# A change to a kernel

A Trainium2 kernel in raw Bass. Each change is traced through the code before it is run; then its result is given, and at the end why.

## The inputs

From the reference program:

~~~python
D_MODEL = 1024
BATCH = 1
SEQ = 512
DEPTH = 4
CHUNK = 64
N_MIXERS = 3
CONV_A_WIDTH = 31
CONV_C_WIDTH = 3
SGU_BLOCK = 128
SGU_HEADS = 8
SGU_WIDTH = 2 * D_MODEL
SGU_GROUP = SGU_WIDTH // SGU_HEADS
D_FF = -(-8 * D_MODEL // (3 * 256)) * 256
D_PLE = 256
ALPHA = (2 * DEPTH) ** 0.25
BETA = (8 * DEPTH) ** -0.25
LN_EPS = 1e-5
N_A = (DEPTH + 2) // 3
N_B = (DEPTH + 1) // 3
N_C = DEPTH // 3
kernel_name = "interleaved_conv_sgu_shortconv_deepnorm_trunk"
_drawn_inputs = setup_inputs
def setup_inputs(seed: int = 0) -> dict:
    key = jax.random.key(seed)
    ks = jax.random.split(key, 32)
    f32 = jnp.float32
    def nrm(k, shape, scale):
        return jax.random.normal(k, shape, f32) * scale
    D, E = D_MODEL, SGU_WIDTH
    return {
        "x": nrm(ks[0], (BATCH, SEQ, D), 1.0),
        "p": nrm(ks[1], (DEPTH, BATCH, SEQ, D_PLE), 1.0),
        "a_w_pw1": nrm(ks[2], (N_A, D, 2 * D), D ** -0.5),
        "a_b_pw1": nrm(ks[3], (N_A, 2 * D), 0.02),
        "a_w_dw": nrm(ks[4], (N_A, CONV_A_WIDTH, D), CONV_A_WIDTH ** -0.5),
        "a_b_dw": nrm(ks[5], (N_A, D), 0.02),
        "a_ln_g": 1.0 + nrm(ks[6], (N_A, D), 0.02),
        "a_ln_b": nrm(ks[7], (N_A, D), 0.02),
        "a_w_pw2": nrm(ks[8], (N_A, D, D), BETA * D ** -0.5),
        "b_w_in": nrm(ks[9], (N_B, D, 2 * E), D ** -0.5),
        "b_b_in": nrm(ks[10], (N_B, 2 * E), 0.02),
        "b_ln_g": 1.0 + nrm(ks[11], (N_B, E), 0.02),
        "b_ln_b": nrm(ks[12], (N_B, E), 0.02),
        "b_w_s": nrm(ks[13], (N_B, SGU_HEADS, SGU_BLOCK, SGU_BLOCK), SGU_BLOCK ** -0.5),
        "b_b_s": 1.0 + nrm(ks[14], (N_B, SGU_HEADS, SGU_BLOCK), 0.02),
        "b_w_out": nrm(ks[15], (N_B, E, D), BETA * E ** -0.5),
        "c_w_in": nrm(ks[16], (N_C, D, 3 * D), D ** -0.5),
        "c_w_conv": nrm(ks[17], (N_C, CONV_C_WIDTH, D), CONV_C_WIDTH ** -0.5),
        "c_w_out": nrm(ks[18], (N_C, D, D), BETA * D ** -0.5),
        "ln1_g": 1.0 + nrm(ks[19], (DEPTH, D), 0.02),
        "ln1_b": nrm(ks[20], (DEPTH, D), 0.02),
        "ln2_g": 1.0 + nrm(ks[21], (DEPTH, D), 0.02),
        "ln2_b": nrm(ks[22], (DEPTH, D), 0.02),
        "ffn_w_gate": nrm(ks[23], (DEPTH, D, D_FF), D ** -0.5),
        "ffn_w_up": nrm(ks[24], (DEPTH, D, D_FF), D ** -0.5),
        "ffn_w_down": nrm(ks[25], (DEPTH, D_FF, D), BETA * D_FF ** -0.5),
        "ple_w_gate": nrm(ks[26], (DEPTH, D, D), D ** -0.5),
        "ple_w_proj": nrm(ks[27], (DEPTH, D_PLE, D), D_PLE ** -0.5),
        "ple_norm_g": 1.0 + nrm(ks[28], (DEPTH, D), 0.02),
    }
def setup_inputs(seed=0):
    import zlib
    import numpy as np
    out = dict(_drawn_inputs(seed))
    spreads = {}
    factors = {'a_b_pw1': 8.0,
     'a_b_dw': 8.0,
     'a_ln_g': 54.896,
     'a_ln_b': 55.532,
     'b_b_in': 8.0,
     'b_ln_g': 64.0,
     'b_ln_b': 64.0,
     'b_b_s': 64.0,
     'ple_norm_g': 3.228,
     'ln1_g': 3.374,
     'ln1_b': 3.429,
     'ln2_g': 3.327,
     'ln2_b': 3.459}
    for name, (base, spread) in spreads.items():
        noise = np.random.default_rng([zlib.crc32(name.encode()), seed]).standard_normal(out[name].shape)
        drawn = base * np.exp(spread * noise) if base else spread * noise
        out[name] = __import__('jax').numpy.asarray(drawn.astype(out[name].dtype))
    for name, factor in factors.items():
        out[name] = (out[name] * factor).astype(out[name].dtype)
    return out
~~~

## The kernel

This version passes the check below. Parts that the changes do not touch are left out, as marked.

~~~python
from contextlib import ExitStack
import concourse.bass as bass
from concourse import mybir
ALU = mybir.AluOpType
ACT = mybir.ActivationFunctionType
F32 = mybir.dt.float32
F32R = mybir.dt.float32r
P = 128
BANK = 512
D_MODEL = 1024
SEQ = 512
DEPTH = 4
CHUNK = 64
X_COLS = 256
TAPS_A = 31
TAPS_C = 3
TAPS_PE = 20
SGU_BLOCK = 128
SGU_HEADS = 8
SGU_WIDTH = 2 * D_MODEL
D_FF = 2816
D_PLE = 256
ALPHA = (2 * DEPTH) ** 0.25
EPS = 1e-5
DT = D_MODEL // P
FT = D_FF // P
ET = SGU_WIDTH // P
TT = SEQ // P
PAD = TAPS_A - 1
UK = 2
RING = 6
TILES = 4
LEAD = 4
HALF = SEQ // 2
SKEW = 4
AHEAD = RING - SKEW
class Group:
    def __init__(self, stage, index, g, unit, units, mark):
        self.stage, self.index, self.g, self.unit, self.units, self.mark = stage, index, g, unit, units, mark
    def used(self, ku):
        return self.mark + ku + 1 if ku < self.units - 1 else self.end()
    def tile(self, j):
        return self.mark + self.units - 1 + j + 1
    def end(self):
        return self.mark + self.units - 1 + TILES
class Stage:
    def __init__(self, kind, layer, k_tiles):
        self.kind, self.layer, self.k_tiles = kind, layer, k_tiles
        self.groups = []
        self.src0 = self.gate0 = self.prod0 = self.norm = self.out0 = self.stats_g = None
# ... lines 51 to 80 left out
    def norm(s):
        s.norm, s.stats_g = at["norm"], at["g"]
        at["norm"] += 1
        freed[at["g"]] = ("var_ready", at["norm"])
        at["g"] += 1
        write(s)
    def norm_halves(s):
        s.norm = at["halves"]
        at["halves"] += 1
    def write(s, tiles=DT):
        s.out0 = at["x"]
        at["x"] += tiles
# ... lines 93 to 121 left out
ROWS = [("ln1_g", DEPTH), ("ln1_b", DEPTH), ("ln2_g", DEPTH), ("ln2_b", DEPTH), ("ple_norm_g", DEPTH),
# ... lines 123 to 125 left out
N_ROWS = 0
# ... lines 127 to 129 left out
ROW_TILES = -(-N_ROWS // P)
N_ROW_DMAS = sum((ROW0[_name] + _n * DT - 1) // P - ROW0[_name] // P + 1 for _name, _n in ROWS)
def trunk(nc, ins, out):
# ... lines 133 to 137 left out
    with ctx:
        base = [nc.sbuf_base]
        def sb(name, words, dt=F32):
            at = -(-base[0] // 32) * 32
            base[0] = at + 4 * words
            return nc.alloc_sbuf_tensor_at(name, [P, words], dt, offset=at), at
        def also(name, words, dt, at):
            return nc.alloc_sbuf_tensor_at(name, [P, words], dt, offset=at)
# ... lines 146 to 148 left out
        xf, _ = sb("xf", DT * SEQ)
# ... lines 150 to 155 left out
        tmp, _ = sb("tmp", 6 * SEQ)
# ... lines 157 to 162 left out
        ones, _ = sb("ones", P)
# ... lines 164 to 166 left out
        psum = ctx.enter_context(nc.psum_tensor("psum", [P, 8 * BANK], F32))
# ... lines 168 to 170 left out
        def tiles(t, m, n=1, width=SEQ):
            return t[:, m * width:(m + n) * width]
        def tile3(t, m, n, width=SEQ):
            return tiles(t, m, n, width).rearrange("p (n s) -> p n s", n=n)
        def many(ap, n):
            return ap.rearrange("p (o w) -> p o w", o=1).broadcast_to([P, n, ap.shape[1]])
        def bank(g, j, n=1):
            b = (g % 2) * TILES + j
            return psum[:, b * BANK:(b + n) * BANK]
        def banks3(g, j, n):
            return bank(g, j, n).rearrange("p (n s) -> p n s", n=n)
        def hcol(ap, h):
            return ap[:, h * HALF:(h + 1) * HALF]
        def tile3h(t, m, n, h):
            return tile3(t, m, n)[:, :, h * HALF:(h + 1) * HALF]
        def pair_bank(g, q, h):
            return bank(g, 2 * h + q).rearrange("p (n s) -> p n s", n=2)
        def pair_banks(g, q):
            return bank(g, 0, TILES).rearrange("p (h q n s) -> p h q n s", h=2, q=2, n=2)[:, :, q]
        def half_bank(s, h, i):
            return bank(s.groups[-1].g + 1 - h, 2 * h + i)
        def by_halves(t, m):
            return tiles(t, m, 2).rearrange("p (n h s) -> p h n s", n=2, h=2)
        def gate_lo(m):
            return (h_hi, DT + m) if m < 6 else (h_lo, DT + m - 6)
        def norm_lo(s, m):
            return (a_lo, m) if s.kind == "mixer_out" else gate_lo(m)
        def col(name, vec, m=0):
            c = ROW0[name] + vec * DT + m
            return prm[:, c:c + 1]
        HL = FT
        CONV_AT = 8 * SEQ
        CW = PAD + SEQ
        conv_x = h_f32[:, CONV_AT:CONV_AT + DT * CW].rearrange("p (m s) -> p m s", m=DT)
        CONV_Y = HL + 8
        PROJ, PROJ_SQ = DT, 0
        V_BIAS, ROW_SUM, B_S, W_T, W_S = HL + 10, HL + 14, HL + 16, HL + 18, HL + 20
        def u_tile(f):
            return (8 + f, h_hi, 8 + f) if f < FT - 8 else (HL + 8 + f - (FT - 8), h_lo, 8 + f - (FT - 8))
# ... lines 210 to 213 left out
        DIAG_A = 2 * DT * SEQ // (TILES * P)
        DIAG_H = CONV_AT // SEQ + -(-DT * CW // SEQ)
        assert TAPS_PE - DIAG_A <= SEQ // P and DIAG_H + TILES <= HL
        def diag(i, k):
            at = (i * DIAG_A + k) * P
            return a_f32[:, at:at + P] if k < DIAG_A else tiles(h_f32, DIAG_H + i)[:, (k - DIAG_A) * P:(k - DIAG_A + 1) * P]
        def following(s):
            return stages[stages.index(s) + 1]
        def lo_of_unit(u):
            return lo_ready, u + 1
# ... lines 224 to 227 left out
        def slot_freed(u):
            return pe_done, used[u - RING]
        def ffn_in(layer):
            return next(s for s in stages if s.kind == "ffn_in" and s.layer == layer)
        def sem(name):
            return ctx.enter_context(nc.semaphore(name))
# ... lines 234 to 236 left out
        pe_done = sem("pe_done")
# ... lines 238 to 255 left out
        z_pair = sem("z_pair")
        sq_first = sem("sq_first")
        sq_pair = sem("sq_pair")
        first_summed = sem("first_summed")
        half_sums = sem("half_sums")
        half_stats = sem("half_stats")
# ... lines 262 to 317 left out
            def __init__(self, eng, s):
                self.eng, self.s, self.n = eng, s, 0
            def add(self, ins_):
                ins_.then_inc(self.s, 1)
                self.n += 1
            def settle(self, back=0):
                if self.n > back:
                    self.eng.wait_ge(self.s, self.n - back)
# ... lines 326 to 350 left out
            def load(u, parts):
                if u >= RING:
                    sp.wait_ge(*slot_freed(u))
                dst = raw_u[u % RING].rearrange("p (a n) -> p a n", a=UK)
                for to, view in parts:
                    sp.dma_start(dst[to], view).then_inc(raw_landed[u % RING], 16)
            def parts_of(s, grp, k0):
                rows, whole = slice(k0, k0 + UK), slice(None)
                if s.kind == "ffn_in":
                    both = [ins[name][s.layer].rearrange("(a p) n -> p a n", p=P) for name in ("ffn_w_gate", "ffn_w_up")]
                    return [((whole, whole, slice(256 * i, 256 * (i + 1))),
                             view[:, rows, 256 * grp.index:256 * (grp.index + 1)]) for i, view in enumerate(both)]
                view, columns = w_src(s)
                starts = [c + step * grp.index for c, step in columns]
                if len(starts) == 2:
                    return [((whole, whole, slice(256 * i, 256 * (i + 1))), view[:, rows, c:c + 256])
                            for i, c in enumerate(starts)]
                return [((whole, i), view[:, k0 + i, starts[0]:starts[0] + BANK]) for i in range(UK)]
            def load_x(c):
                sp.dma_start(x_in.rearrange("p (t d) -> p t d", t=TT)[:, :, c * X_COLS:(c + 1) * X_COLS],
                             ins["x"][0].rearrange("(t p) d -> p t d", p=P)[:, :, c * X_COLS:(c + 1) * X_COLS])\
                  .then_inc(x_landed[c], 16)
# ... lines 373 to 413 left out
        def _(pool):
            pool.memset(ident[:, :], 0.0).then_inc(const_ready, 1)
            pool.memset(ones[:, :], 1.0 / D_MODEL).then_inc(const_ready, 1)
            pool.wait_ge(const_ready, 1)
            pool.affine_select(out=ident[:, :], in_=ident[:, :], compare_op=ALU.not_equal, fill=1.0,
                               base=0, pattern=[[-1, P]], channel_multiplier=1).then_inc(const_ready, 1)
        @block.tensor
        def _(pe):
            pe.wait_ge(const_ready, 3)
            def turn_x(m):
                pe.wait_ge(x_landed[m * P // X_COLS], 16)
                if m >= TILES:
                    pe.wait_ge(xf_ready, m - TILES + 1)
                for t in range(TT):
                    last = pe.transpose(bank(1, m % TILES)[:, t * P:(t + 1) * P],
                                        x_in[:, t * D_MODEL + m * P:t * D_MODEL + (m + 1) * P], ident[:, :])
                last.then_inc(x_t_done, 1)
            def turn_rows():
                pe.wait_ge(row_landed, 16 * N_ROW_DMAS)
                pe.wait_ge(xf_ready, DT)
                for r in range(ROW_TILES):
                    k = min(P, N_ROWS - r * P)
                    pe.transpose(psum[:, TILES * BANK + r * P:TILES * BANK + r * P + k],
                                 h_f32[0:k, CONV_Y * SEQ + r * P:CONV_Y * SEQ + (r + 1) * P],
                                 ident[0:k, 0:k]).then_inc(prm_t_done, 1)
            def take_half(g):
                if g >= 2:
                    name, count = freed[g - 2]
                    pe.wait_ge(by_name[name], count)
                elif g == 1:
                    pe.wait_ge(prm_ready, 2)
            def operands(slot, a, j, hi, lo, by_token):
                if by_token:
                    return (*(x[:, j * P:(j + 1) * P] for x in (hi, lo)),
                            *(x[slot][:, a * BANK:(a + 1) * BANK] for x in (hi_u, lo_u)))
                return (*(x[slot][:, a * BANK + j * P:a * BANK + (j + 1) * P] for x in (hi_u, lo_u)), hi, lo)
            def unit_by_k(s, grp, ku, waits):
                slot, by_token = (grp.unit + ku) % RING, s.kind == "sgu_v"
                first = grp.unit == 0
                for a in range(UK):
# ... lines 454 to 458 left out
                    if waits:
                        pe.wait_ge(x_hi_ready, s.src0 + k + 1)
                        for j in range(TILES):
                            st_hi, st_lo, mv_hi, mv_lo = operands(slot, a, j, hi, lo, by_token)
                            st, mv = (st_hi, mv_lo) if by_token else (st_lo, mv_hi)
                            pe.matmul(bank(grp.g, j), st, mv, start=(k == 0), stop=False)
                            pe.matmul(bank(grp.g, j), st_hi, mv_hi, start=False, stop=False)
                        pe.wait_ge(x_ready, s.src0 + k + 1)
                        for j in range(TILES):
                            st_hi, st_lo, mv_hi, mv_lo = operands(slot, a, j, hi, lo, by_token)
                            st, mv = (st_lo, mv_hi) if by_token else (st_hi, mv_lo)
                            done = pe.matmul(bank(grp.g, j), st, mv, start=False, stop=False)
                        continue
                    for j in range(TILES):
                        st_hi, st_lo, mv_hi, mv_lo = operands(slot, a, j, hi, lo, by_token)
                        pe.matmul(bank(grp.g, j), st_lo, mv_hi, start=(k == 0), stop=False)
                        pe.matmul(bank(grp.g, j), st_hi, mv_lo, start=False, stop=False)
                        done = pe.matmul(bank(grp.g, j), st_hi, mv_hi, start=False, stop=False)
                done.then_inc(pe_done, 1)
            def unit_by_tile(s, grp, ku, waits):
# ... lines 479 to 482 left out
                    pe.wait_ge(x_ready, s.src0 + (ku + 1) * UK)
                for j in range(TILES):
                    for a in range(UK):
                        k = ku * UK + a
                        st_hi, st_lo, mv_hi, mv_lo = operands(slot, a, j, *source(s, k), by_token)
                        pe.matmul(bank(grp.g, j), st_lo, mv_hi, start=(k == 0), stop=False)
                        pe.matmul(bank(grp.g, j), st_hi, mv_lo, start=False, stop=False)
                        done = pe.matmul(bank(grp.g, j), st_hi, mv_hi, start=False, stop=(a == UK - 1))
                    done.then_inc(pe_done, 1)
            def source(s, k):
                if s.kind in ("conv_in", "sgu_u", "sgu_v", "short_in", "short_gate", "ffn_out"):
                    return tiles(h_hi, k), tiles(h_lo, k)
                if s.kind == "ple_gate":
                    t, m = gate_lo(k)
                    return tiles(a_hi, k), tiles(t, m)
                if s.kind == "mixer_out" and s.layer % 3 == 1:
                    hi = tiles(h_hi, k) if k < DT else tiles(h_lo, k - DT)
                    _, t, m = u_tile(k)
                    return hi, tiles(t, m)
                if s.kind == "ple_proj":
                    return tiles(pt_hi, k), tiles(pt_lo, k)
                return tiles(a_hi, k), tiles(a_lo, k)
            def centre(s):
                pe.wait_ge(ysum_ready, s.norm + 1)
                take_half(s.stats_g)
                pe.matmul(bank(s.stats_g, 0), ones_r[:, :], ysum[:, :], start=True, stop=True).then_inc(centre_done, 1)
            def stats(s):
                n = s.norm
                sum_z, sum_sq = bank(s.stats_g, 1), bank(s.stats_g, 2)
                z7 = tiles(h_f32, CONV_Y + DT - 1)
                pe.wait_ge(sums_ready, 2 * n + 1)
                pe.matmul(sum_z, ones[:, :], tiles(tmp, 5), start=True, stop=False)
                pe.wait_ge(z_ready, 5 * n + 5)
                pe.matmul(sum_z, ones[:, :], z7, start=False, stop=True).then_inc(stats_done, 1)
                pe.wait_ge(sq_ready, 5 * n + 5)
                pe.matmul(sum_sq, ones[:, :], tiles(tmp, 3), start=True, stop=False)
                pe.wait_ge(sums_ready, 2 * n + 2)
                pe.matmul(sum_sq, ones[:, :], tiles(tmp, 4), start=False, stop=True).then_inc(stats_done, 1)
            def centre_half(s, h):
                pe.wait_ge(y_ready, 2 * s.norm + h + 1)
                if s.kind == "ffn_out" and h == 0:
                    pe.wait_ge(proj_freed, 2 * s.layer + 2)
                pe.matmul(hcol(bank(s.groups[-1].g + 1, h), 0), ones_r[:, :], hcol(ysum, h),
                          start=True, stop=True).then_inc(y_centred, 1)
            def stats_half(s, h):
                e = 2 * s.norm + h
                pe.wait_ge(half_sums, 2 * e + 1)
                pe.matmul(hcol(half_bank(s, h, 0), 0), ones[:, :], hcol(tiles(tmp, 5), h), start=True, stop=True)\
                    .then_inc(half_stats, 1)
                pe.wait_ge(half_sums, 2 * e + 2)
                pe.matmul(hcol(half_bank(s, h, 1), 0), ones[:, :], hcol(tiles(tmp, 4), h), start=True, stop=True)\
                    .then_inc(half_stats, 1)
            def rms_sum(s):
                pe.wait_ge(rms_sums, s.layer + 1)
                pe.matmul(bank(s.groups[-1].g + 1, 2), ones[:, :], tiles(a_f32, PROJ_SQ), start=True, stop=True)\
                    .then_inc(rms_done, 1)
            def half_term(grp, slot, a, j, h, st, mv, start=False, stop=False):
                w = st[slot][:, a * BANK + j * P:a * BANK + (j + 1) * P]
                return pe.matmul(hcol(bank(grp.g, 2 * h + j // 2), j % 2), w, hcol(mv, h), start=start, stop=stop, skip_group_check=True)
            def half_by_k(s, grp, ku, h, normed=None, between=None):
                slot = (grp.unit + ku) % RING
                for a in range(UK):
                    k = ku * UK + a
                    hi, lo = source(s, k)
                    if normed is not None:
                        pe.wait_ge(half_hi, DT * (2 * normed.norm + h) + k + 1)
                    for j in range(TILES):
                        half_term(grp, slot, a, j, h, lo_u, hi, start=(k == 0 and j % 2 == 0))
                        half_term(grp, slot, a, j, h, hi_u, hi)
                    if normed is not None:
                        pe.wait_ge(half_lo, TILES * (2 * normed.norm + h) + k // 2 + 1)
                    for j in range(TILES):
                        done = half_term(grp, slot, a, j, h, hi_u, lo)
                    if a == 0 and between is not None:
                        between()
                return done
            def half_by_tile(s, grp, ku, h, signal, normed=None):
                slot = (grp.unit + ku) % RING
                if normed is not None:
                    pe.wait_ge(half_hi, DT * (2 * normed.norm + h) + (ku + 1) * UK)
                    pe.wait_ge(half_lo, TILES * (2 * normed.norm + h) + ku + 1)
                for j in range(TILES):
                    for a in range(UK):
                        hi, lo = source(s, ku * UK + a)
                        half_term(grp, slot, a, j, h, lo_u, hi)
                        half_term(grp, slot, a, j, h, hi_u, lo)
                        done = half_term(grp, slot, a, j, h, hi_u, hi, stop=(a == UK - 1))
                    done.then_inc(signal, 1)
            def last_group(s, grp):
                whole = grp.units - SKEW
                for ku in range(whole):
                    pe.wait_ge(*lo_of_unit(grp.unit + ku))
                    half_by_k(s, grp, ku, 0)
                    half_by_k(s, grp, ku, 1).then_inc(pe_done, 1)
                    if ku == 0:
                        centre_half(s, 0)
                        centre_half(s, 1)
# ... lines 580 to 588 left out
                for ku in range(whole, grp.units - 1):
                    half_by_k(s, grp, ku, 1, between=(lambda: stats_half(s, 0)) if ku == whole + 1 else None)\
                        .then_inc(pe_done, 1)
                half_by_tile(s, grp, grp.units - 1, 1, pe_done)
            def first_groups(s, grp, second, normed):
                take_half(grp.g)
                for ku in range(grp.units):
                    pe.wait_ge(*lo_of_unit(grp.unit + ku))
                    half_by_k(s, grp, ku, 0, normed, (lambda: stats_half(normed, 1)) if ku == 2 else None)
                take_half(second.g)
                for ku in range(AHEAD):
# ... lines 600 to 612 left out
            def embed(s):
                name, count = freed[s.groups[0].g - 1]
                pe.wait_ge(by_name[name], count)
                pe.wait_ge(p_landed, 16 * (s.layer + 1))
                for k in range(2):
                    o = bank(s.groups[0].g + 1, k)
                    for t in range(TT):
                        last = pe.transpose(o[:, t * P:(t + 1) * P],
                                            p_raw[:, t * D_PLE + k * P:t * D_PLE + (k + 1) * P], ident[:, :])
                    last.then_inc(pt_done, 1)
            def group(s, grp):
                for ku in range(grp.units):
                    pe.wait_ge(*lo_of_unit(grp.unit + ku))
                    if s.kind == "ffn_out" and grp.index == 0:
                        pe.wait_ge(hidden_ready, len(ffn_in(s.layer).groups) * s.layer + ku + 1)
                    if s.kind == "ple_proj" and grp.index == 0:
                        pe.wait_ge(pt_ready, 2 * (s.layer + 1))
                    waits = grp.index == 0 and s.kind not in ("ffn_out", "ple_proj")
                    (unit_by_tile if ku == grp.units - 1 else unit_by_k)(s, grp, ku, waits)
                    if s.kind == "ffn_out" and ku == 6:
                        embed(s)
            turn_x(0)
            turn_x(1)
            for s in stages:
                for grp in s.groups:
# ... lines 638 to 646 left out
                    if s.kind == "sgu_v" and grp.index == 0:
                        take_half(s.table_g)
                        pe.wait_ge(sgu_landed, 48)
                        for h in range(SGU_HEADS):
                            last = pe.transpose(bank(s.table_g, 0, 2)[:, h * P:(h + 1) * P],
                                                tiles(h_f32, W_S, 2)[:, h * P:(h + 1) * P], ident[:, :])
                        last.then_inc(ws_t_done, 1)
                    if s.kind == "sgu_v" and grp.index == 1:
                        pe.wait_ge(ws_t_ready, 1)
                        for i in range(2):
                            last = pe.matmul(bank(s.table_g, 2 + i), ones[:, :], tiles(h_f32, W_T + i),
                                             start=True, stop=True)
                        last.then_inc(rowsum_done, 1)
                if s.kind == "conv_in":
                    take_half(s.taps_g)
                    for i in range(TILES):
                        pe.wait_ge(prod_ready, s.prod0 + 3 + i // 2)
                        pe.wait_ge(diag_ready, TILES * (s.layer // 3) + i + 1)
                        for k in range(TAPS_PE):
                            last = pe.matmul(bank(s.taps_g, i), diag(i, k), conv_x[:, TILES + i, k:k + SEQ],
                                             start=(k == 0), stop=(k == TAPS_PE - 1))
                        last.then_inc(taps_done, 1)
                        if i == 2:
                            centre(s)
                    stats(s)
                if s.kind == "sgu_u":
                    pe.wait_ge(v_ready, TT)
                    for f in range(ET):
# ... lines 675 to 678 left out
                        for t in range(TT):
                            last = pe.matmul(bank(g, f % TILES)[:, t * P:(t + 1) * P],
                                             v[:, t, f * P:(f + 1) * P],
                                             tiles(h_f32, W_T, 2)[:, head * P:(head + 1) * P], start=True, stop=True)
                        last.then_inc(mix_done, 1)
            for half in range(2):
                g = stages[-1].groups[half].g
                pe.wait_ge(gate_ready, totals["gate"] - 2 + 2 * half)
                for m in range(TILES * half, TILES * (half + 1)):
                    pe.wait_ge(upd_ready, DT * (DEPTH - 1) + m + 1)
                    for t in range(TT):
                        last = pe.transpose(bank(g, t)[:, (m % TILES) * P:(m % TILES + 1) * P],
                                            xf[:, m * SEQ + t * P:m * SEQ + (t + 1) * P], ident[:, :])
                last.then_inc(out_t_done, 1)
        @block.scalar
        def _(act):
            own = Steps(act, act_step)
            act.wait_ge(const_ready, 3)
            def split(u):
                act.wait_ge(raw_landed[u % RING], 32 * (u // RING + 1))
                act.copy(hi_u[u % RING], raw_u[u % RING]).then_inc(hi_ready, 1)
            split_end = [0]
            def split_to(end):
                for u in range(split_end[0], min(end, totals["unit"])):
                    split(u)
                split_end[0] = max(end, split_end[0])
            act.copy(ones_r[:, :], ones[:, :]).then_inc(prm_ready, 1)
            for m in range(DT):
                if m % UK == 0:
                    split_to(m // UK + 1)
                act.wait_ge(xf_ready, m + 1)
                act.copy(tiles(h_hi, m), tiles(xf, m)).then_inc(x_hi_ready, 1)
            split_to(RING)
            act.wait_ge(prm_t_done, ROW_TILES)
            act.copy(prm[:, 0:N_ROWS], psum[:, TILES * BANK:TILES * BANK + N_ROWS]).then_inc(prm_ready, 1)
            act.wait_ge(prm_ready, 2)
            def load_sqrt():
                own.settle()
                own.add(act.activation(small[:, 120:121], ones[:, 0:1], ACT.Sqrt))
            def norm_first(s, z):
                n = s.norm
                act.wait_ge(centre_done, n + 1)
                act.activation(mean[:, :], bank(s.stats_g, 0), ACT.Copy, scale=2.0).then_inc(centre_saved, 1)
                act.wait_ge(z_ready, 5 * n + 1)
                act.activation(tiles(tmp, 0, 4), z(0, 4), ACT.Square).then_inc(sq_ready, 1)
            def embed(s, k):
                act.wait_ge(pt_done, 2 * s.layer + k + 1)
                act.copy(tiles(pt_hi, k), bank(s.groups[0].g + 1, k)).then_inc(pt_hi_ready, 1)
            def half_centre(s, h):
                act.wait_ge(y_centred, 2 * s.norm + h + 1)
                act.activation(hcol(mean, h), hcol(bank(s.groups[-1].g + 1, h), 0), ACT.Copy, scale=2.0)\
                    .then_inc(centre_kept, 1)
            def half_first_squares(s, h):
                act.wait_ge(z_centred, 2 * s.norm + h + 1)
                act.activation(tile3h(tmp, 0, 4, h), tile3h(xf, 0, 4, h), ACT.Square).then_inc(sq_first, 1)
            def half_squares(s, h):
                act.wait_ge(first_summed, 2 * s.norm + h + 1)
                for q in range(2):
                    act.wait_ge(z_pair, 4 * s.norm + 2 * h + q + 1)
                    act.activation(tile3h(tmp, 2 * q, 2, h), tile3h(xf, TILES + 2 * q, 2, h), ACT.Square)\
                        .then_inc(sq_pair, 1)
            def half_moments(s, h):
                at = hcol(half_bank(s, h, 0), 0)
                act.wait_ge(half_stats, 2 * (2 * s.norm + h) + 1)
                act.activation(hcol(var, h), at, ACT.Square).then_inc(half_mean, 1)
                act.copy(hcol(mean, h), at).then_inc(half_mean, 1)
            def half_root(s, h):
                act.wait_ge(half_var, 2 * s.norm + h + 1)
                act.activation(hcol(var, h), hcol(var, h), ACT.Sqrt).then_inc(half_std, 1)
            def half_affine_pair(s, h, q):
                e = 2 * s.norm + h
# ... lines 750 to 760 left out
            def split_more(n=1):
                split_to(split_end[0] + n)
# ... lines 763 to 780 left out
            def norm_second(s, z):
                n = s.norm
                act.wait_ge(part_summed, n + 1)
                for j in range(TILES):
                    act.wait_ge(z_ready, 5 * n + 2 + j)
                    act.activation(tiles(tmp, j), z(TILES + j, 1), ACT.Square).then_inc(sq_ready, 1)
            def norm_root(s):
                n = s.norm
                load_sqrt()
                act.wait_ge(stats_done, 2 * n + 1)
                act.activation(var[:, :], bank(s.stats_g, 1), ACT.Square).then_inc(mean_saved, 1)
                act.copy(mean[:, :], bank(s.stats_g, 1)).then_inc(mean_saved, 1)
                act.wait_ge(var_ready, n + 1)
                act.activation(var[:, :], var[:, :], ACT.Sqrt).then_inc(std_ready, 1)
            def norm_finish(s, z, func, gain, bias, vec, out_hi):
                n = s.norm
                for m in range(DT):
                    act.wait_ge(norm_ready, DT * n + m + 1)
                    affine = {"bias": col(bias, vec, m), "scale": col(gain, vec, m)}
                    act.activation(tiles(out_hi, m), z(m, 1), func, **affine).then_inc(x_hi_ready, 1)
                    act.wait_ge(x_hi_ready, s.out0 + m + 1)
                    act.activation(z(m, 1), z(m, 1), func, **affine).then_inc(affine_ready, 1)
            def hi_of(ready, count, out, tile):
                act.wait_ge(ready, count)
                act.copy(out, tile).then_inc(x_hi_ready, 1)
            def ffn_in_epilogue(s, grp):
                hidden = slice(2 * SEQ * grp.index, 2 * SEQ * (grp.index + 1))
                act.wait_ge(pe_done, grp.tile(1))
                if grp.index < 2:
                    act.activation(by_halves(tmp, 2 * (grp.g % 2)), pair_banks(grp.g, 0), ACT.Silu).then_inc(gate_ready, 1)
                else:
                    act.activation(tiles(tmp, 2 * (grp.g % 2), 2), bank(grp.g, 0, 2), ACT.Silu).then_inc(gate_ready, 1)
                act.wait_ge(prod_ready, s.prod0 + grp.index + 1)
                act.copy(h_hi[:, hidden], tiles(tmp, 4, 2)).then_inc(prod_hi, 1)
            def epilogue(s, grp):
# ... lines 816 to 818 left out
                if s.kind == "conv_in":
                    for i in range(2):
                        act.wait_ge(pe_done, grp.tile(2 + i))
                        ins_ = act.activation(tiles(tmp, 2 * (g % 2) + i), bank(g, 2 + i), ACT.Sigmoid,
                                              bias=col("a_b_pw1", 2 * (s.layer // 3) + 1, 2 * grp.index + i))
                        own.add(ins_) if i == 0 else ins_.then_inc(gate_ready, 1)
                    for k in range(TAPS_PE):
                        ins_ = act.activation(diag(grp.index, k), ident[:, :], ACT.Copy,
                                              scale=col("a_w_dw", s.layer // 3 * TAPS_A + k, TILES + grp.index))
                        own.add(ins_) if k < TAPS_PE - 1 else ins_.then_inc(diag_ready, 1)
                    if grp.index == 3:
                        y = lambda m, n: tiles(h_f32, CONV_Y + m, n)
# ... lines 831 to 835 left out
                if s.kind == "short_in":
                    act.wait_ge(pe_done, grp.tile(1))
# ... lines 838 to 842 left out
                if s.kind == "sgu_u":
                    for j in range(TILES):
                        f = TILES * grp.index + j
                        act.wait_ge(pe_done, grp.tile(j))
                        ins_ = act.activation(tiles(h_f32, u_tile(f)[0]), bank(g, j), ACT.Gelu_apprx_tanh,
                                              bias=col("b_b_in", f // DT, f % DT))
                        own.add(ins_) if j < TILES - 1 else ins_.then_inc(gelu_u, 1)
                    if grp.index == 3:
                        for f in range(ET):
# ... lines 852 to 860 left out
                if s.kind == "ple_gate":
                    if grp.index == 1:
                        act.wait_ge(upd_ready, DT * s.layer + TILES)
                    for h in range(2):
                        act.wait_ge(pe_done, grp.tile(2 * h + 1))
# ... lines 866 to 869 left out
            def proj_squares(s, i):
                act.wait_ge(proj_freed, 2 * s.layer + i + 1)
                act.activation(tiles(a_f32, PROJ_SQ + TILES * i, 4), tiles(a_f32, PROJ + TILES * i, 4), ACT.Square)\
                    .then_inc(proj_sq, 1)
            def mixer_out(s):
                first, last = s.groups
                split_to(first.unit + first.units + LEAD)
                for h in range(2):
                    half_centre(s, h)
                    half_first_squares(s, h)
                split_to(last.unit + last.units + AHEAD)
                last_group(s)
            def ffn_out_first(s):
                grp = s.groups[0]
                split_to(grp.unit + 9)
                embed(s, 0)
                embed(s, 1)
                split_to(grp.unit + grp.units + LEAD)
            def ple_proj(s):
                for i in range(2):
                    proj_squares(s, i)
                    split_more()
            def ffn_out_last(s):
                grp = s.groups[0]
                for h in range(2):
                    half_centre(s, h)
                for h in range(2):
                    half_first_squares(s, h)
                split_more(4)
                load_sqrt()
                act.wait_ge(rms_var, s.layer + 1)
                act.activation(var[:, :], var[:, :], ACT.Sqrt).then_inc(rms_std, 1)
                split_to(grp.unit + grp.units + AHEAD)
                last_group(s)
# ... lines 904 to 920 left out
        def _(dve):
            own = Steps(dve, dve_step)
            def lo_of(ready, count, out_lo, x, out_hi):
                dve.wait_ge(ready, count)
                dve.tensor_tensor(out_lo, x, out_hi.bitcast(F32), ALU.subtract).then_inc(x_ready, 1)
            lo_end = [0]
            def weight_lo(u):
                dve.wait_ge(hi_ready, u + 1)
                dve.tensor_tensor(lo_u[u % RING], raw_u[u % RING], hi_u[u % RING].bitcast(F32), ALU.subtract)\
                   .then_inc(lo_ready, 1)
            def lo_to(end):
                for u in range(lo_end[0], min(end, totals["unit"])):
                    weight_lo(u)
                lo_end[0] = max(end, lo_end[0])
            def lo_more(n=1):
                lo_to(lo_end[0] + n)
            for m in range(0, DT, UK):
                for i in range(m, m + UK):
                    dve.wait_ge(x_t_done, i + 1)
                    dve.tensor_copy(tiles(xf, i), bank(1, i % TILES)).then_inc(xf_ready, 1)
                lo_to(m // UK + 1)
                for i in range(m, m + UK):
                    dve.wait_ge(xf_ready, i + 1)
                    lo_of(x_hi_ready, i + 1, tiles(h_lo, i), tiles(xf, i), tiles(h_hi, i))
            lo_to(RING)
            dve.wait_ge(prm_ready, 2)
            def three(ap, n):
                return ap.rearrange("p (n s) -> p n s", n=n)
            def norm_centre_sum(z):
                own.settle()
                own.add(dve.tensor_tensor(tiles(tmp, 4, 2), z(0, 2), z(2, 2), ALU.add))
                own.settle()
                dve.tensor_tensor(ysum[:, :], tiles(tmp, 4), tiles(tmp, 5), ALU.add).then_inc(ysum_ready, 1)
            def norm_sums(s, z):
                n = s.norm
                dve.wait_ge(z_ready, 5 * n + 1)
                own.add(dve.tensor_tensor(tiles(tmp, 4, 2), z(0, 2), z(2, 2), ALU.add))
                own.settle()
                own.add(dve.tensor_tensor(tiles(tmp, 5), tiles(tmp, 4), tiles(tmp, 5), ALU.add))
                dve.wait_ge(sq_ready, 5 * n + 1)
                own.add(dve.tensor_tensor(tiles(tmp, 0, 2), tiles(tmp, 0, 2), tiles(tmp, 2, 2), ALU.add))
                own.settle()
                dve.tensor_tensor(tiles(tmp, 4), tiles(tmp, 0), tiles(tmp, 1), ALU.add).then_inc(part_summed, 1)
            def norm_last(s, z, g, complete):
                n = s.norm
                sum_z, sum_sq = tiles(tmp, 5), tiles(tmp, 4)
                dve.wait_ge(part_summed, n + 1)
                own.settle()
                def add(total, what, done=None):
                    own.settle()
                    ins_ = dve.tensor_tensor(total, total, what, ALU.add)
                    own.add(ins_) if done is None else ins_.then_inc(done, 1)
                for j in range(TILES):
                    dve.wait_ge(*complete(j))
                    dve.tensor_tensor(z(TILES + j, 1), bank(g, j), z(TILES + j, 1), ALU.add).then_inc(z_ready, 1)
                    if j >= 1:
                        dve.wait_ge(z_ready, 5 * n + 1 + j)
                        add(sum_z, z(TILES + j - 1, 1), sums_ready if j == 3 else None)
                    if j >= 2:
                        dve.wait_ge(sq_ready, 5 * n + j)
                        add(sum_sq, tiles(tmp, j - 2))
                dve.wait_ge(sq_ready, 5 * n + 4)
                add(sum_sq, tiles(tmp, 2), sums_ready)
            def norm_root(s, z):
                n = s.norm
                dve.wait_ge(mean_saved, 2 * n + 2)
                own.add(dve.tensor_tensor(z(0, 1), z(0, 1), mean[:, :], ALU.subtract))
                dve.wait_ge(stats_done, 2 * n + 2)
                dve.scalar_tensor_tensor(var[:, :], bank(s.stats_g, 2), EPS, var[:, :], ALU.add, ALU.subtract)\
                   .then_inc(var_ready, 1)
                own.add(dve.tensor_tensor(z(1, 1), z(1, 1), mean[:, :], ALU.subtract))
                dve.wait_ge(std_ready, n + 1)
                own.add(dve.reciprocal(rstd[:, :], var[:, :]))
            def norm_finish(s, z, out_hi, out_lo):
                n = s.norm
                for m in range(DT + 1):
                    if m < DT:
                        if m >= 2:
                            own.add(dve.tensor_tensor(z(m, 1), z(m, 1), mean[:, :], ALU.subtract))
                        own.settle()
                        dve.tensor_tensor(z(m, 1), z(m, 1), rstd[:, :], ALU.mult).then_inc(norm_ready, 1)
                    if m >= 1:
                        lo_of(affine_ready, DT * n + m, tiles(out_lo, m - 1), z(m - 1, 1), tiles(out_hi, m - 1))
            def last_enter(s, grp):
                for q in range(2):
                    dve.wait_ge(pe_done, grp.tile(2 * q + 1))
                    z = tiles(xf, 2 * q, 2)
                    own.add(dve.scalar_tensor_tensor(z, z, ALPHA, bank(grp.g, 2 * q, 2), ALU.mult, ALU.add))
                own.settle()
                for h in range(2):
                    own.add(dve.tensor_tensor(tile3h(tmp, 4, 2, h), tile3h(xf, 0, 2, h), tile3h(xf, 2, 2, h), ALU.add))
                    own.settle()
                    dve.tensor_tensor(hcol(ysum, h), hcol(tiles(tmp, 4), h), hcol(tiles(tmp, 5), h), ALU.add)\
                       .then_inc(y_ready, 1)
            def half_centre(s, h):
                dve.wait_ge(centre_kept, 2 * s.norm + h + 1)
                z = tile3h(xf, 0, 4, h)
                dve.tensor_tensor(z, z, many(hcol(mean, h), 4), ALU.subtract).then_inc(z_centred, 1)
                z = tile3h(xf, 4, 4, h)
                own.add(dve.scalar_tensor_tensor(z, z, ALPHA, many(hcol(mean, h), 4), ALU.mult, ALU.subtract))
            def half_first_sums(s, h):
                dve.wait_ge(z_centred, 2 * s.norm + h + 1)
                own.add(dve.tensor_tensor(tile3h(tmp, 4, 2, h), tile3h(xf, 0, 2, h), tile3h(xf, 2, 2, h), ALU.add))
                own.settle()
                t4, t5 = hcol(tiles(tmp, 4), h), hcol(tiles(tmp, 5), h)
                own.add(dve.tensor_tensor(t5, t4, t5, ALU.add))
                dve.wait_ge(sq_first, 2 * s.norm + h + 1)
                own.add(dve.tensor_tensor(tile3h(tmp, 0, 2, h), tile3h(tmp, 0, 2, h), tile3h(tmp, 2, 2, h), ALU.add))
                own.settle()
                dve.tensor_tensor(t4, hcol(tiles(tmp, 0), h), hcol(tiles(tmp, 1), h), ALU.add)\
                   .then_inc(first_summed, 1)
            def half_evict(s, grp, h):
                own.settle()
                for q in range(2):
                    if h == 0:
                        dve.wait_ge(half_done, TILES * s.norm + 2 * q + 2)
                    else:
                        dve.wait_ge(pe_done, grp.tile(2 * q + 1))
                    z = tile3h(xf, TILES + 2 * q, 2, h)
                    dve.tensor_tensor(z, pair_bank(grp.g, q, h), z, ALU.add).then_inc(z_pair, 1)
            def half_sums_of(s, h):
                n = s.norm
                t4, t5 = hcol(tiles(tmp, 4), h), hcol(tiles(tmp, 5), h)
                dve.wait_ge(first_summed, 2 * n + h + 1)
                for j in range(TILES):
                    dve.wait_ge(z_pair, 4 * n + 2 * h + j // 2 + 1)
                    own.settle()
                    ins_ = dve.tensor_tensor(t5, t5, hcol(tiles(xf, TILES + j), h), ALU.add)
                    own.add(ins_) if j < 3 else ins_.then_inc(half_sums, 1)
                dve.wait_ge(sq_pair, 4 * n + 2 * h + 2)
                own.add(dve.tensor_tensor(tile3h(tmp, 0, 2, h), tile3h(tmp, 0, 2, h), tile3h(tmp, 2, 2, h), ALU.add))
                own.settle()
                own.add(dve.tensor_tensor(t4, t4, hcol(tiles(tmp, 0), h), ALU.add))
                own.settle()
                dve.tensor_tensor(t4, t4, hcol(tiles(tmp, 1), h), ALU.add).then_inc(half_sums, 1)
            def half_less_mean(s, h, q):
                z = tile3h(xf, 2 * q, 2, h)
                own.add(dve.tensor_tensor(z, z, many(hcol(mean, h), 2), ALU.subtract))
            def half_root(s, h):
                e = 2 * s.norm + h
                dve.wait_ge(half_mean, 2 * e + 2)
                half_less_mean(s, h, 0)
                dve.wait_ge(half_stats, 2 * e + 2)
                dve.scalar_tensor_tensor(hcol(var, h), hcol(half_bank(s, h, 1), 0), EPS, hcol(var, h),
                                         ALU.add, ALU.subtract).then_inc(half_var, 1)
                half_less_mean(s, h, 1)
                dve.wait_ge(half_std, e + 1)
                own.add(dve.reciprocal(hcol(rstd, h), hcol(var, h)))
            def half_scale(s, h, q):
                if q >= 2:
                    half_less_mean(s, h, q)
                own.settle()
                z = tile3h(xf, 2 * q, 2, h)
                dve.tensor_tensor(z, z, many(hcol(rstd, h), 2), ALU.mult).then_inc(half_norm, 1)
            def half_lo_pair(s, h, q):
                dve.wait_ge(half_affine, DT * (2 * s.norm + h) + 2 * q + 2)
                t, m = norm_lo(s, 2 * q)
                dve.tensor_tensor(tile3h(t, m, 2, h), tile3h(xf, 2 * q, 2, h), tile3h(a_hi.bitcast(F32), 2 * q, 2, h),
                                  ALU.subtract).then_inc(half_lo, 1)
            def last_finish(s, grp):
                half_evict(s, grp, 0)
                half_sums_of(s, 0)
                if s.kind == "mixer_out" and grp.units == SKEW:
                    half_first_sums(s, 1)
                half_root(s, 0)
                half_scale(s, 0, 0)
                half_scale(s, 0, 1)
                half_lo_pair(s, 0, 0)
                lo_more()
                half_scale(s, 0, 2)
# ... lines 1091 to 1105 left out
            def mixer_out(s):
                first, last = s.groups
                lo_to(last.unit + LEAD - 1)
                last_enter(s, first)
                lo_to(last.unit + LEAD)
                half_centre(s, 0)
                half_first_sums(s, 0)
                half_centre(s, 1)
                if last.units > SKEW:
                    half_first_sums(s, 1)
                lo_to(last.unit + last.units + AHEAD)
                last_finish(s, last)
            def ffn_out_first(s):
                grp = s.groups[0]
                lo_to(grp.unit + 9)
                embed(s, 0)
                embed(s, 1)
                lo_to(grp.unit + grp.units + LEAD - 1)
                last_enter(s, grp)
                lo_more()
            def ple_proj(s):
                for i in range(2):
                    proj_out(s, i)
                    lo_more()
            def ffn_out_last(s):
                grp = s.groups[0]
                for h in range(2):
                    half_centre(s, h)
                    half_first_sums(s, h)
                lo_more()
                rms_sum(s)
                lo_more(3)
                rms_scale(s)
                lo_to(grp.unit + grp.units + AHEAD)
                last_finish(s, grp)
            def rms_sum(s):
                sq = PROJ_SQ
                dve.wait_ge(proj_sq, 2 * s.layer + 2)
                own.add(dve.tensor_tensor(tiles(a_f32, sq, 4), tiles(a_f32, sq, 4), tiles(a_f32, sq + 4, 4), ALU.add))
                own.settle()
                own.add(dve.tensor_tensor(tiles(a_f32, sq, 2), tiles(a_f32, sq, 2), tiles(a_f32, sq + 2, 2), ALU.add))
                own.settle()
                dve.tensor_tensor(tiles(a_f32, sq), tiles(a_f32, sq), tiles(a_f32, sq + 1), ALU.add).then_inc(rms_sums, 1)
            def rms_scale(s):
                dve.wait_ge(rms_done, s.layer + 1)
                dve.tensor_scalar(var[:, :], bank(s.groups[-1].g + 1, 2), EPS, None, ALU.add).then_inc(rms_var, 1)
                dve.wait_ge(rms_std, s.layer + 1)
                own.add(dve.reciprocal(rstd[:, :], var[:, :]))
                own.settle()
                pr = three(tiles(a_f32, PROJ, DT), DT)
                own.add(dve.tensor_tensor(pr, pr, many(rstd[:, :], DT), ALU.mult))
                own.settle()
            def embed(s, k):
                dve.wait_ge(pt_hi_ready, 2 * s.layer + k + 1)
                dve.tensor_tensor(tiles(pt_lo, k), bank(s.groups[0].g + 1, k), tiles(pt_hi, k).bitcast(F32), ALU.subtract)\
                   .then_inc(pt_ready, 1)
            def proj_out(s, i):
                dve.wait_ge(pe_done, s.groups[i].end())
                dve.tensor_copy(tiles(a_f32, PROJ + TILES * i, 4), bank(s.groups[i].g, 0, 4)).then_inc(proj_freed, 1)
            def convolve(s, m0, w_name, w0, first, end, taps, bias, fresh=True, lo_end_at=0):
                for k in range(first, end):
                    if k > first and (k - first) % 3 == 0:
                        lo_to(min(lo_end[0] + 1, lo_end_at))
                    for m in (m0, m0 + 1):
# ... lines 1170 to 1175 left out
                        elif k == first and fresh:
                            own.add(dve.tensor_scalar(y, x, w, None, ALU.mult))
                        else:
                            own.add(dve.scalar_tensor_tensor(y, x, w, y, ALU.mult, ALU.add))
            def gated_input(s, grp):
                gate = tiles(tmp, 2 * (grp.g % 2), 2)
                dve.wait_ge(gate_ready, s.gate0 + grp.index + 1)
                for i in range(2):
                    m = 2 * grp.index + i
                    ins_ = dve.scalar_tensor_tensor(conv_x[:, m, PAD:PAD + SEQ], bank(grp.g, i),
                                                    col("a_b_pw1", 2 * (s.layer // 3), m), tiles(gate, i),
                                                    ALU.add, ALU.mult)
                    own.add(ins_) if i == 0 else ins_.then_inc(prod_ready, 1)
                dve.wait_ge(prod_ready, s.prod0 + grp.index + 1)
            def ffn_in_epilogue(s, grp):
# ... lines 1191 to 1196 left out
                dve.wait_ge(pe_done, grp.tile(3))
# ... lines 1198 to 1206 left out
            def epilogue(s, grp):
# ... lines 1208 to 1287 left out
                if s.kind == "ple_gate":
                    for j in range(TILES + 1):
                        m = TILES * grp.index + j
                        if j < TILES:
# ... lines 1292 to 1295 left out
                            own.settle()
                            dve.tensor_tensor(tiles(xf, m), tiles(xf, m), tiles(tmp, j), ALU.add).then_inc(upd_ready, 1)
                        if j >= 1 and s.layer < DEPTH - 1:
                            lo_of(x_hi_ready, s.out0 + m, tiles(h_lo, m - 1), tiles(xf, m - 1), tiles(h_hi, m - 1))
# ... lines 1300 to 1320 left out
            def shift_of(f):
                return tiles(h_f32, V_BIAS, 4)[:, f * P:(f + 1) * P]
# ... lines 1323 to 1356 left out
_INS = ["x", "p", "a_w_pw1", "a_b_pw1", "a_w_dw", "a_b_dw", "a_ln_g", "a_ln_b", "a_w_pw2",
# ... lines 1358 to 1360 left out
def kernel(**inputs):
# ... lines 1362 to 1366 left out
    for name in _INS:
        a = _np.ascontiguousarray(inputs[name])
        arrays[f"in_{name}_dram"] = a
        ins[name] = nc.dram_tensor(f"in_{name}_dram", a.shape, mybir.dt.from_np(a.dtype), kind="ExternalInput").ap()
    out = nc.dram_tensor("out_0_dram", (1, SEQ, D_MODEL), F32, kind="ExternalOutput").ap()
# ... lines 1372 to 1375 left out
~~~

## The check

Each version is built for the chip and then run in the instruction-level simulator with its race detector on. The run must end, and the outputs must be finite and agree with the reference within bounds. A version can fail by a data race, a semaphore race, a deadlock, NaN or inf, wrong values, a read of memory that it has not written, or a refusal by the build. The simulator fills memory that was never written with NaN and refuses most reads of bytes that still belong to an earlier tile.

## Change 1, to the kernel above

~~~diff
--- before.py
+++ after.py
@@ -525,13 +525,18 @@
                 pe.matmul(hcol(bank(s.groups[-1].g + 1, h), 0), ones_r[:, :], hcol(ysum, h),
                           start=True, stop=True).then_inc(y_centred, 1)
             def stats_half(s, h):
-                e = 2 * s.norm + h
-                pe.wait_ge(half_sums, 2 * e + 1)
-                pe.matmul(hcol(half_bank(s, h, 0), 0), ones[:, :], hcol(tiles(tmp, 5), h), start=True, stop=True)\
-                    .then_inc(half_stats, 1)
-                pe.wait_ge(half_sums, 2 * e + 2)
-                pe.matmul(hcol(half_bank(s, h, 1), 0), ones[:, :], hcol(tiles(tmp, 4), h), start=True, stop=True)\
-                    .then_inc(half_stats, 1)
+                sum_z, sum_sq = hcol(half_bank(s, h, 0), 0), hcol(half_bank(s, h, 1), 0)
+                if h == 0:
+                    pe.wait_ge(half_sums, 3 * s.norm + 1)
+                else:
+                    pe.wait_ge(first_summed, 2 * s.norm + 2)
+                last = pe.matmul(sum_z, ones[:, :], hcol(tiles(tmp, 5), h), start=True, stop=(h == 0))
+                for j in range(TILES if h == 1 else 0):
+                    pe.wait_ge(z_pair, 4 * s.norm + 2 * h + j // 2 + 1)
+                    last = pe.matmul(sum_z, ones[:, :], hcol(tiles(xf, TILES + j), h), start=False, stop=(j == TILES - 1))
+                last.then_inc(half_stats, 1)
+                pe.wait_ge(half_sums, 3 * s.norm + h + 2)
+                pe.matmul(sum_sq, ones[:, :], hcol(tiles(tmp, 4), h), start=True, stop=True).then_inc(half_stats, 1)
             def rms_sum(s):
                 pe.wait_ge(rms_sums, s.layer + 1)
                 pe.matmul(bank(s.groups[-1].g + 1, 2), ones[:, :], tiles(a_f32, PROJ_SQ), start=True, stop=True)\
@@ -1042,7 +1047,7 @@
                 n = s.norm
                 t4, t5 = hcol(tiles(tmp, 4), h), hcol(tiles(tmp, 5), h)
                 dve.wait_ge(first_summed, 2 * n + h + 1)
-                for j in range(TILES):
+                for j in range(TILES if h == 0 else 0):
                     dve.wait_ge(z_pair, 4 * n + 2 * h + j // 2 + 1)
                     own.settle()
                     ins_ = dve.tensor_tensor(t5, t5, hcol(tiles(xf, TILES + j), h), ALU.add)
~~~

### Trace

1. The diff, in order.
- `stats_half`: names `sum_z`, `sum_sq` for the same two half banks. For h=1 the first wait moves from `half_sums` to `first_summed`, and four matmuls over `tiles(xf, TILES + j)` follow, gated by `z_pair`. The `half_sums` targets become 3n+1, 3n+2 and 3n+3.
- `half_sums_of`: the t5 loop runs only for h=0, so for h=1 one `half_sums` increment, four adds, their `z_pair` waits and their settles go.

2. Counts on `half_sums`. Per norm, h=0 gives one increment at j=3 and one on the final t4 add; h=1 gives only the final one, so three in all. For n=0 PE waits for 1 and 2 at h=0, then `3*0 + 1 + 2` = 3 at h=1. For n=1: 4, 5, 6; for n=7: 22, 23, 24. These match. The printed code has no other wait on `half_sums`, and one engine raises it in program order, so no different increment can meet a wait.

3. Counts on the two new waits. `first_summed` rises once per `half_first_sums`, two per norm, and `2 * s.norm + 2` is the h=1 one. `z_pair` rises four times per norm: h=0 gives 4n+1 and 4n+2, h=1 gives 4n+3 and 4n+4. The new matmuls wait for 4n+3 at j=0,1 and 4n+4 at j=2,3. Pair q=0 covers xf tiles 4 and 5, pair q=1 tiles 6 and 7. The values are right.

4. Is tmp tile 5 half 1 written when `first_summed` reaches 2n+2? `own.add(dve.tensor_tensor(t5, t4, t5, ALU.add))` is followed by an `own.settle()` before the instruction that carries `first_summed`. That settle closes the question.

5. Are the new operands legal and the sum correct? `hcol(tiles(xf, TILES + j), h)` is float32 in SBUF, [128, 256], the same form as the tmp operand. One matmul has start=True at t5, three have no flag, and j=3 stops. t5 holds the sum of tiles 0 to 3, tiles 4 to 7 are added, and `ones` divides by 1024. For h=0 the range is empty, `stop=(h == 0)` is true and `last` is the only matmul. Arithmetic is unchanged up to rounding.

6. Can DVE overwrite xf tiles 4 to 7, half 1, while PE reads them? The next write is `half_less_mean` in `half_scale(s, 1, 2)`, program-ordered behind `half_root(s, 1)`. That waits for `half_mean` 2e+2, which ACT raises after `half_stats` 2e+1, carried by the last sum_z matmul. The Trainium skill's TensorE page says matmuls complete in program order, so every read is finished. tmp tile 5 is covered by the same chain.

7. Does DVE lose an ordering with the removed loop? In h=1 the t4 chain waits for `sq_pair` 4n+4; ACT raised it after waiting for `z_pair` 4n+4, so the evicted tiles have landed. The tmp tiles 0 to 3 are also ordered by `sq_pair`, and settles stand between the remaining adds. Nothing is lost on the DVE side.

8. Now the bank that sum_z writes. `half_bank(s, 1, 0)` is `bank(s.groups[-1].g + 1 - 1, 2)`, that is `bank(g, 2)` of the last group itself. `half_term` places h=1, j=0 and j=1 results at `bank(grp.g, 2 * h + j // 2)` = `bank(g, 2)`, with j=0 in columns 0..255. sum_z at `hcol(..., 0)` is exactly columns 0..255. With g even this is physical bank 2. The j=0 product for tokens 256..511 therefore lies where sum_z will go.

9. Who reads that product? `half_evict(s, grp, 1)` at q=0 reads `pair_bank(grp.g, 0, 1)` = `bank(g, 2)` and raises `z_pair` to 4n+3. Before the change, PE waited for `half_sums` 2e+1, raised after the t5 loop had waited for `z_pair` 4n+3 and 4n+4, so the eviction was over. Now the t5 matmul, start=True, waits only for `first_summed` 2n+2. The `z_pair` wait comes one matmul too late to protect it.

10. Does `first_summed` 2n+2 follow the eviction? In `mixer_out` with units above 4, `half_first_sums(s, 1)` runs before `last_finish`; in `ffn_out_last` it runs in the loop before `rms_sum`; with units equal to 4 it runs after `half_sums_of(s, 0)`. In the first two cases it can be met while the last group's matmuls still run. It cannot stand for the eviction.

11. Does something else on PE's path order it? The call is in `first_groups`, ku=2, after a=0. `take_half(grp.g)` concerns the next group's g+1 and waits for `freed[g - 1]`; the wait for `freed[g]` is in `take_half(second.g)`, after the ku loop. `lo_of_unit` for ku=2 is met by the first `lo_more()` in `last_finish`, printed before `half_scale(s, 0, 2)`. The operand waits at k=4 are `half_hi` 16n+5 and `half_lo` 8n+3, both h=0 results of pair q=2.

12. Could `half_lo` 8n+3 follow the eviction? It comes from `half_lo_pair(s, 0, 2)`, whose place relative to `half_evict(s, grp, 1)` is in left-out lines of `last_finish`. The ACT order is left out too. Printed lines show half 0 being normalised between weight splits while PE runs the half-1 skewed units. Nothing in the data of pair q=2, half 0, depends on half 1, and no printed wait joins it to the half-1 eviction.

13. Deadlock check. DVE's h=1 eviction needs `pe_done` of `half_by_tile(..., 1, pe_done)`, issued before `first_groups`. PE at ku=2 then waits for `first_summed`, `z_pair` and `half_sums`, whose DVE producers need nothing PE issues later on the printed path. No cycle appears.

14. Weighing. Counts, operands, SBUF lifetimes and DVE self-ordering hold. The fault expected first is PE's start=True write into `bank(g, 2)`, columns 0..255, unordered with DVE's read in `half_evict` at h=1, q=0. The Trainium skill's PSUM page calls TensorE writing and VectorE reading one bank and quadrant together a collision; a PE write before the read would also destroy the product. The forecast is a data race, with one reservation: the left-out order in `last_finish` could supply an incidental ordering.

Verdict before the run: it fails with a data race (chance of passing: 17 in 100).

### Result

The version failed with a data race.

~~~text
PsumBankConflict: PSUM bank conflict (core 0): PE WRITE(psum) and the earlier DVE READ(psum) both use PSUM bank 6, partitions 0-31, and nothing orders them: the earlier instruction is DVE instruction #306 and engine PE is only synchronized with DVE instructions through #305.
Prior Instruction I-19309 : DVE TensorTensor wait:S[pe_done]>=40 out=[dt.float32@xf_52_set+2304:[[4096, 128], [512, 2], [1, 256]]] in=[dt.float32@psum_set+3072:[[4096, 128], [1, 512]], dt.float32@xf_52_set+2304:[[4096, 128], [512, 2], [1, 256]]] op=AluOpType.add  update:S[z_pair]++1
Current Instruction I-2376 :  PE Matmult wait:S[first_summed]>=2 out=[dt.float32@psum_set+3072:[[4096, 128], [1, 256]]] in=[dt.float32@tmp_59_set+2816:[[3072, 128], [1, 256]], dt.float32@ones_66_set:[[128, 128], [1, 128]]] start_tensor_calc=True stop_tensor_calc=False tile_size=(128, 128) tile_position=(0, 0) 
~~~

## Trying a fix

Steps 9 and 10 found it. Bank 6 is `bank(g, 2)` with g odd; DVE #306, updating `z_pair`, reads it, while the matmul waits only for `first_summed` 2. The opening matmul needs `z_pair` 4n+3 too, kept beside `first_summed`, which covers t5.

~~~diff
--- before.py
+++ after.py
@@ -531,4 +531,5 @@
                 else:
                     pe.wait_ge(first_summed, 2 * s.norm + 2)
+                    pe.wait_ge(z_pair, 4 * s.norm + 3)
                 last = pe.matmul(sum_z, ones[:, :], hcol(tiles(tmp, 5), h), start=True, stop=(h == 0))
                 for j in range(TILES if h == 1 else 0):
~~~

`z_pair` 4n+3 completes only with the q=0, half-1 eviction, which reads both column halves of `bank(g, 2)`, so the start=True write follows it. The sum_sq bank is covered by `half_sums` 3n+3, behind `sq_pair` and `z_pair` 4n+4. The same wait already stood one matmul later, so no deadlock is added. The remaining risk is a second fault hidden behind the first, perhaps on xf tiles 4 to 7 in left-out lines. Chance of passing: 90 in 100.

The patched version passed the check.

The pass confirms that ordering the t5 matmul behind the q=0, half-1 eviction cures the fault; the patched version was not run on a chip. It adds no more order than the bank needs. The t5 matmul gives up running ahead of that eviction, while the four matmuls over xf and the shorter `half_sums_of` stay. The feared fault on xf tiles 4 to 7 did not show. No other printed place needs the wait.

## Why change 1 failed

The deciding rule is the simulator's bank conflict: two engines on one PSUM bank and partitions need an order between them. The Trainium skill's PSUM page gives the chip side: a TensorE write and a VectorE read on one bank and quadrant at once collide, with mostly wrong data read. Before the change, the `half_sums` wait 2e + 1 came after the t5 loop's `z_pair` waits. The opening matmul also overwrites columns 0 to 255 of that bank, so a write before the read would lose the j=0 product even without a collision. A chip can therefore compute wrong values; no version was run on one.

The trace in hindsight. The forecast was right, and steps 8 and 9 decided it. Step 8 worked the case "With g even"; the reported case has g odd. Step 10 named the first two placements of `half_first_sums(s, 1)` as open to the overlap. The report comes from the third: `first_summed` 2 is norm 0, the layer 0 `mixer_out`, whose last group has 8 / 2 = 4 units. There too `first_summed` came before the eviction.

Steps 12 and 14 left open whether the unprinted part of `last_finish` orders the eviction first. The message settles it: nothing PE had waited for reached the eviction. Steps 6 and 13 also leaned on that part, for the h=1 `half_root` order and the absence of a cycle. The patched version supports both in the simulator.

To carry over. When a matmul is moved ahead of an old wait, check which other engine may still access the PSUM bank it writes, not only whether its SBUF operands are ready. With `start=True`, also check that nothing unread remains in the columns it overwrites. A wait placed after that first write protects later operands but not the bank.
